# A change to a kernel

A Trainium2 kernel in raw Bass. Each change is traced through the code before it is run; then its result is given, and at the end why.

## The inputs

From the reference program:

~~~python
D_MODEL = 1024
BATCH = 1
SEQ = 1024
DEPTH = 1
MIX_WIDTH = D_MODEL
SB_HEADS = 8
SB_HEAD_DIM = 64
SB_WIDTH = SB_HEADS * SB_HEAD_DIM
SB_SCALE = SB_HEAD_DIM ** -0.5
MLA_HEADS = 4
QK_NOPE = 128
QK_ROPE = 64
V_DIM = 128
Q_LORA = 256
KV_LORA = 128
MLA_WIDTH = MLA_HEADS * V_DIM
MLA_SCALE = (QK_NOPE + QK_ROPE) ** -0.5
ROPE_BASE = 10000.0
IN_COLS = 3 * SB_WIDTH + Q_LORA + KV_LORA + QK_ROPE
D_FF = 4 * D_MODEL
BLOCK_Q = 128
NORM_EPS = 1e-6
_first_inputs = first_inputs
_narrow_inputs = first_inputs
DEPTH_2 = 2
BLOCK = 128
HEAD_DIM = 64
N_HEADS_FOX = 16
N_HEADS_DIL = 16
WIDTH_FOX = N_HEADS_FOX * HEAD_DIM
WIDTH_DIL = N_HEADS_DIL * HEAD_DIM
DIL_PATTERNS = ((128, 1), (512, 4), (2048, 16))
N_HEADS_RET = 4
RET_QK_DIM = 256
RET_V_DIM = 512
RET_CHUNK = 128
ROT_BASE = 10000.0
EPS = 1e-6
NEG = -1e30
N_EVEN = (DEPTH_2 + 1) // 2
N_ODD = DEPTH_2 // 2
EVEN_IN = 4 * WIDTH_FOX + N_HEADS_FOX + 4 * WIDTH_DIL
EVEN_MIX = WIDTH_FOX + WIDTH_DIL
f32 = jnp.float32
def setup_inputs(seed=0):
    out = dict(first_inputs(seed))
    for name, value in second_inputs(seed + 1).items():
        if name != "x":
            out[name + "_2"] = value
    return out
def setup_inputs(seed=0):
    import zlib
    import numpy as np
    out = dict(_drawn_inputs(seed))
    spreads = {}
    factors = {'even_norm_2': 8.0, 'even_b_f_2': 3.947, 'odd_norm_2': 64.0, 'final_norm_2': 7.38}
    for name, (base, spread) in spreads.items():
        noise = np.random.default_rng([zlib.crc32(name.encode()), seed]).standard_normal(out[name].shape)
        drawn = base * np.exp(spread * noise) if base else spread * noise
        out[name] = __import__('jax').numpy.asarray(drawn.astype(out[name].dtype))
    for name, factor in factors.items():
        out[name] = (out[name] * factor).astype(out[name].dtype)
    return out
~~~

## The kernel

This version passes the check below. Parts that the changes do not touch are left out, as marked.

~~~python
from contextlib import ExitStack
import numpy as np
import concourse.bass as bass
from concourse import mybir
ALU = mybir.AluOpType
ACT = mybir.ActivationFunctionType
F32 = mybir.dt.float32
FR = mybir.dt.float32r
BF16 = mybir.dt.bfloat16
I32 = mybir.dt.int32
P = 128
SEQ = 1024
D = 1024
KT = D // P
TT = SEQ // P
HALF = 512
EPS = 1e-6
NEG = -1e30
SB_HEADS, SB_DIM = 8, 64
SB_WIDTH = SB_HEADS * SB_DIM
MLA_HEADS, NOPE, ROPE, V_DIM = 4, 128, 64, 128
Q_LORA, KV_LORA = 256, 128
# ... lines 23 to 29 left out
RET_HEADS, RET_QK, RET_V = 4, 256, 512
# ... lines 31 to 37 left out
    def __init__(self, sem):
        self.sem = sem
        self.base = 0
    def at(self, v):
        return v + self.base
    def close(self, counts):
        self.base += counts
# ... lines 45 to 52 left out
    half = RET_QK // 2
# ... lines 54 to 64 left out
def program(nc, x, positions, attn_norm_g, w_in, q_a_norm_g, w_q_b, kv_a_norm_g, w_kv_b, sb_out_norm_g,
# ... lines 66 to 70 left out
    def allocator(ctx, stage):
        def sb(name, shape, dt=F32):
            return ctx.enter_context(nc.sbuf_tensor(f"{stage}_{name}", shape, dt))
        return sb
    sb0 = allocator(top, "all")
    ps = top.enter_context(nc.psum_tensor("ps", [P, 8, HALF], F32))
# ... lines 77 to 82 left out
    stored = sem("stored")
    squares = sem("squares")
    squares_dve = sem("squares_dve")
    mean_sq = sem("mean_sq")
    ln_done = sem("ln_done")
    root = sem("root")
# ... lines 89 to 91 left out
    hi_done = sem("hi_done")
    lo_done = sem("lo_done")
    w_raw = [sem(f"w_raw{i}") for i in range(5)]
    w_go = sem("w_go")
    w_hi = sem("w_hi")
    w_lo = sem("w_lo")
    w_used = sem("w_used")
    dense_done = sem("dense_done")
    dense_out = sem("dense_out")
# ... lines 101 to 117 left out
    av_done = sem("av_done")
# ... lines 119 to 124 left out
    rot_step = sem("rot_step")
    decayed = sem("decayed")
    pv_done = sem("pv_done")
    stats_done = sem("stats_done")
# ... lines 129 to 132 left out
    step_dve = sem("step_dve")
# ... lines 134 to 162 left out
    UH = sb0("u_hi", [P, KT, SEQ], FR)
    UL = sb0("u_lo", [P, KT, SEQ], FR)
# ... lines 165 to 168 left out
    ones = sb0("ones", [P, P])
    R = sb0("roots_spread", [P, SEQ])
    small = sb0("small", [P, P])
    LATENTS = (Q_LORA + KV_LORA) // P
    NGAIN = 5 * KT + LATENTS
    gain_cols = small[:, 0:NGAIN]
    sums = small[:, NGAIN:NGAIN + 4 * KT].rearrange("p (a t) -> p a t", t=TT)
# ... lines 176 to 182 left out
    flat = lambda g: g.rearrange("a n -> (a n)")
    one = lambda g: g.rearrange("a k n -> (a k) n")
# ... lines 185 to 189 left out
        def _(act):
            load_exp_and_ln()
        @block.sync
        def _(sp):
            sp.sem_inc(stored.sem, 16)
        @block.vector
        def _(dve):
            for m in h_out:
                dve.sem_inc(m.sem, 16)
            dve.sem_inc(head_out.sem, 1)
            dve.sem_inc(y_out.sem, 1)
        @block.gpsimd
        def _(pool):
            nc.gpsimd.memset(ident[:], 0.0).then_inc(step_pool.sem, 1)
            nc.gpsimd.memset(mask_causal[:], 0.0).then_inc(step_pool.sem, 1)
            nc.gpsimd.memset(mask_strict[:], 0.0).then_inc(step_pool.sem, 1)
            nc.gpsimd.memset(ones[:], 1.0)
            pool.wait_ge(step_pool.sem, step_pool.at(3))
            nc.gpsimd.affine_select(out=ident[:], in_=ident[:], compare_op=ALU.not_equal, fill=1.0, base=0,
                                    pattern=[[-1, P]], channel_multiplier=1).then_inc(step_pool.sem, 1)
            nc.gpsimd.affine_select(out=mask_causal[:], in_=mask_causal[:], compare_op=ALU.is_ge, fill=NEG,
                                    base=0, pattern=[[-1, P]], channel_multiplier=1)
            nc.gpsimd.affine_select(out=mask_strict[:], in_=mask_strict[:], compare_op=ALU.is_gt, fill=NEG,
                                    base=0, pattern=[[-1, P]], channel_multiplier=1)
            pool.wait_ge(step_pool.sem, step_pool.at(4))
            nc.gpsimd.tensor_copy(ident16[:], ident[:]).then_inc(step_pool.sem, 1)
# ... lines 216 to 219 left out
    def rstd_chain_act(act, v, ln, r):
        act.wait_ge(mean_sq.sem, mean_sq.at(1))
        nc.scalar.activation(ln, v, ACT.Ln).then_inc(ln_done.sem, 1)
        act.wait_ge(ln_done.sem, ln_done.at(1))
        nc.scalar.activation(r, ln, ACT.Exp, scale=-0.5).then_inc(root.sem, 1)
# ... lines 225 to 240 left out
    def norm_stage(stage, segments, src=None, resident=None, dest=None, in_place=False, hi=None, lo=None, save=None,
                   ahead=None, opening=True, beside=None):
        ctx = ExitStack()
        sb = allocator(ctx, stage)
# ... lines 245 to 254 left out
        ss, v, ln, r, q = (stat[:, i] for i in range(5))
# ... lines 256 to 260 left out
        block = nc.Block()
# ... lines 262 to 286 left out
            def _(pool):
                if ahead is not None:
                    w, per, unit = ahead
                    w_open_pool(pool, w)
                    for u in range(w.slots):
                        w_split(pool, w, 0, per, u, fresh=True)
                if beside is not None:
                    beside(pool)
            @block.scalar
            def _(act):
                for t in range(0, TT, 2):
                    if src is not None:
                        act.wait_ge(tile_in[t // 2].sem, tile_in[t // 2].at(16))
                    if t:
                        act.wait_ge(squares.sem, squares.at(t // 2 * ns))
                    for s, (c0, w, g) in enumerate(segments):
                        nc.scalar.activation(junk[:, c0:c0 + w], xt[:, t, c0:c0 + w], ACT.Square,
                                             accum_out=ss[:, s, t:t + 1]).then_inc(squares.sem, 1)
                rstd_chain_act(act, v, ln, r)
                if turning:
                    for t in range(TT):
                        for g in range(ng):
                            n = ng * t + g
                            act.wait_ge(turned.sem, turned.at(n + 1))
                            nc.scalar.activation(hi[place(t, g)], banks(n), ACT.Copy).then_inc(hi_done.sem, 1)
# ... lines 312 to 354 left out
            def _(pe):
                if ahead is not None:
                    w_open_pe(pe, ahead[0], opening)
                if turning:
                    for t in range(TT):
                        pe.wait_ge(normed.sem, normed.at(t + 1))
                        for g in range(ng):
                            n = ng * t + g
                            if n >= 4:
                                pe.wait_ge(lo_done.sem, lo_done.at(n - 3))
                            for c, k in enumerate(groups[g]):
                                last = nc.tensor.transpose(ps[:, n % 4, c * P:c * P + P],
                                                           xn[:, t % 2, k * P:k * P + P], ident[:])
                            last.then_inc(turned.sem, 1)
# ... lines 369 to 386 left out
    def turn_norm_stage(stage, segments, hi, lo, src=None, resident=None, save=None, ahead=None, opening=True,
                        beside=None, diagonal=None, more=(), idle=(0, 0)):
        ctx = ExitStack()
        sb = allocator(ctx, stage)
# ... lines 391 to 394 left out
        GT_ = TT // 2
# ... lines 396 to 414 left out
        block = nc.Block()
        with block:
# ... lines 417 to 438 left out
            def _(pool):
                if ahead is not None:
                    w, per, unit = ahead
                    w_open_pool(pool, w)
                    pool.wait_ge(normed.sem, normed.at(TT))
                    for u in range(w.slots):
                        w_split(pool, w, 0, per, u, fresh=True)
                if beside is not None:
                    beside(pool)
# ... lines 448 to 478 left out
            def _(dve):
# ... lines 480 to 512 left out
                def diagonals(g):
                    ss, v, ln, r, q = group_stat(g)
# ... lines 515 to 596 left out
    def turn_act(act, gain, twice=False):
        v, ln = roots[:, 2, :], roots[:, 3, :]
# ... lines 599 to 613 left out
        for half in range(2):
            last = nc.scalar.activation(R[:, half * HALF:(half + 1) * HALF], ps[:, ROOT_BANK + half, :], ACT.Copy)
        last.then_inc(spread_out.sem, 1)
    def turn_dve(dve, gain, twice=False):
# ... lines 618 to 641 left out
        if twice:
# ... lines 643 to 647 left out
            nc.vector.tensor_scalar(v, v, 1.0 / D, EPS, ALU.mult, ALU.add).then_inc(turn_mean.sem, 1)
# ... lines 649 to 667 left out
    class Slots:
        def __init__(self, parts):
            self.parts = parts
        def __getitem__(self, at):
# ... lines 672 to 681 stand in the diff
                                          for parts, t in zip((base.raw, base.hi, base.lo) if base else (0, 0, 0),
                                                              (raw, hi, lo)))
    def w_load(sp, w, it, per, u, parts):
        sp.wait_ge(w_lo.sem, w_lo.at(it * per + u + 1))
        for dst, src in parts(w.raw[:, u % w.slots, :]):
            sp.dma_start(dst, src).then_inc(w_raw[u % w.slots].sem, 16)
    def w_open_pool(pool, w):
        pool.sem_inc(w_lo.sem, w.slots)
    def w_open_low(pool):
        pool.sem_inc(w_lo.sem, LOW_UNITS)
    def w_open_pe(pe, w, opening=True):
        pe.sem_inc(w_used.sem, w.slots - (1 if opening else 0))
# ... lines 694 to 697 left out
    def w_split(pool, w, it, per, u, loads=1, fresh=False, narrow=0):
        s = u % w.slots
        uses = per // w.slots
        pool.wait_ge(w_raw[s].sem, w_raw[s].at((it * uses + u // w.slots + 1) * 16 * loads))
        if not fresh:
            pool.wait_ge(w_used.sem, w_used.at(it * per + u + 1))
        pool.sem_inc(w_go.sem, 1)
        raw, hi, lo = w.raw[:, s, :], w.hi[:, s, :], w.lo[:, s, :]
        if u < narrow:
            raw, hi, lo = apart(raw, RET_QK), together(hi, RET_QK), together(lo, RET_QK)
        nc.gpsimd.tensor_copy(hi, raw).then_inc(w_hi.sem, 1)
# ... lines 709 to 712 left out
    def w_close(w, rounds, per, opening=True):
# ... lines 714 to 730 left out
    def w_split_all(pool, w, rounds, per, ahead, narrow=0):
# ... lines 732 to 742 left out
    def turn_ident(dst, times):
        for _ in range(times):
            nc.tensor.transpose(dst, ident[:], ident[:])
    def product(dst, lhs, rhs, first, last, opens=False):
# ... lines 747 to 755 left out
    def dense_unit(w, u, dst, half, opens=False):
        tiles = w_tiles(w, u)
# ... lines 758 to 767 left out
    def out_unit(weight):
        rows = weight.rearrange("(k p) n -> p k n", p=P)
# ... lines 770 to 781 left out
    def ret_unit(weight):
        rows = weight.rearrange("(k p) n -> p k n", p=P)
        qk_w, v_w = RET_HEADS * RET_QK, RET_HEADS * RET_V
        def unit(it, u):
            if u < 4:
                a, base = u % 2, qk_w * (u // 2)
                return lambda raw: [(raw.rearrange("p (k c) -> p k c", c=RET_QK),
                                     rows[:, 4 * a:4 * a + 4, bass.ds(it * RET_QK + base, RET_QK)])]
            if u < 8:
                a = u - 4
                return lambda raw: [(raw.rearrange("p (k c) -> p k c", c=RET_V),
                                     rows[:, 2 * a:2 * a + 2, bass.ds(it * RET_V + 2 * qk_w, RET_V)])]
            return cols(weight, it * RET_V + 2 * qk_w + v_w + (u - 8) * P)
# ... lines 795 to 801 stand in the diff
        ND = 2 * per
        KN, QN, VN, RC, RS = (X[:, i, :] for i in range(5))
        NEXT = (KN, QN, VN)
        QHL, KHH, KLO = (sb(name, [P, 2, SEQ], FR) for name in ("q_hi_lo", "k_hi_hi", "k_lo"))
        V = sb("v", [P, 2, TT, P])
# ... lines 807 to 810 left out
        PT = sb("probsT", [P, RING, HALF])
# ... lines 812 to 822 stand in the diff
        O = ps[:, 6, :]
        DENSE = ps[:, 7, :]
        CYCLES = 8
        NCY = CYCLES * rounds
        STEPS = 3 * CYCLES
# ... lines 828 to 855 left out
        PIECES = [1] * STEPS
        PIECES[2] = PIECES[5] = PIECES[8] = PIECES[20] = 2
        PIECES[9] = PIECES[21] = PIECES[22] = PIECES[23] = 0
# ... lines 859 to 873 left out
        def main(hh):
# ... lines 875 to 880 stand in the diff
            def _(sp):
                sp.dma_start(pos, positions.rearrange("b s -> (b s)").partition_broadcast(P))\
                    .then_inc(step_pos.sem, 16)
                sp.dma_start(rf[:], tables["rope"]).then_inc(step_pos.sem, 16)
                for p in range(1, rounds):
                    for u in range(per):
                        w_load(sp, w, p, per, u, cols(weight, p * P + bases[u]))
                for v, unit in enumerate(low_units + latent_units):
                    w_load(sp, w, rounds + v // per, per, v % per, unit)
            @block.gpsimd
            def _(pool):
                nc.gpsimd.memset(KLO[SB_DIM:P, 0, :].bitcast(F32), 0.0).then_inc(step_pool.sem, 1)
                pool.wait_ge(step_pool.sem, step_pool.at(1))
# ... lines 894 to 911 stand in the diff
                    m = main(hh)
                    n = 2 * (2 * p + hh)
                    pool.wait_ge(dense_out.sem, dense_out.at(ND * p + 2))
# ... lines 915 to 917 left out
                    pool.sem_inc(w_go.sem, 1)
                    nc.gpsimd.tensor_copy(KHH[m, hh, :], KN[m, :]).then_inc(doubled.sem, 1)
# ... lines 920 to 928 left out
                for p in range(1, rounds):
                    split_unit(per * (p + 1))
                    split_keys(p, 0)
                    split_unit(per * (p + 1) + 1)
# ... lines 933 to 941 stand in the diff
                    n, piece = e // 4, e % 4
# ... lines 943 to 945 left out
                    tiles = w_tiles(w, u)
# ... lines 947 to 949 left out
                    if piece == 3:
                        last.then_inc(dense_done.sem, 1)
                def turn_v(p, g):
                    pe.wait_ge(dense_out.sem, dense_out.at(ND * p + ND))
# ... lines 954 to 959 left out
                def scores(long, c):
# ... lines 961 to 965 left out
                        pe.wait_ge(doubled.sem, doubled.at(2 * g + 2))
# ... lines 967 to 972 stand in the diff
                        c1 = max(min(c0 + HALF, n), c0 + 2 * P)
# ... lines 974 to 986 left out
                def weigh(h):
# ... lines 988 to 995 left out
                    for i, j in enumerate(js):
# ... lines 997 to 1002 stand in the diff
# ... lines 1003 to 1008 left out
                for h in range(3 * NCY):
# ... lines 1010 to 1018 left out
                    for e in eighths_at(h):
                        if e % 4 == 0:
                            pe.wait_ge(dense_out.sem, dense_out.at(ND * nxt + e // 4))
                            if e == 0:
                                pe.wait_ge(v_out_dve.sem, v_out_dve.at(2 * nxt))
                        eighth(nxt, e, DENSE)
                    if k == 1:
                        weigh(h - 1)
# ... lines 1027 to 1032 stand in the diff
                    u, half = n // 2, n % 2
# ... lines 1034 to 1040 left out
                    act.wait_ge(dense_done.sem, dense_done.at(ND * p + n + 1))
                    nc.scalar.activation(NEXT[u][:, half * HALF:(half + 1) * HALF], src, ACT.Copy,
                                         scale=SB_DIM ** -0.5 if u == 1 and p < rounds else 1.0)\
                        .then_inc(dense_out.sem, 1)
                def split_of(p, hh, i):
# ... lines 1046 to 1049 left out
                    act.wait_ge(dense_out.sem, dense_out.at(ND * p + 2 + 2 * i))
# ... lines 1051 to 1105 left out
                for h in range(3 * NCY):
# ... lines 1107 to 1125 left out
                    if nxt < rounds:
                        for hh, i in SPLITS.get(s, ()):
# ... lines 1128 to 1136 stand in the diff
                    g = 2 * p + hh
# ... lines 1138 to 1141 left out
                def v_rows(p, g):
                    dve.wait_ge(v_turned.sem, v_turned.at(2 * p + g + 1))
                    nc.vector.tensor_copy(V[:, p % 2, 4 * g:4 * g + 4, :],
                                          DENSE.rearrange("p (t c) -> p t c", c=P)).then_inc(v_out_dve.sem, 1)
                def later(long, c):
# ... lines 1147 to 1158 left out
                    nc.vector.tensor_tensor(r, S, r, ALU.subtract).then_inc(scores_taken.sem, 1)
                def rope_half(n):
                    i, half = divmod(n - 2 * per, 2)
                    at = slice(half * HALF, (half + 1) * HALF)
                    dve.wait_ge(dense_done.sem, dense_done.at(ND * rounds + n + 1))
# ... lines 1164 to 1211 left out
                for h in range(3 * NCY):
# ... lines 1213 to 1224 left out
                    if nxt < rounds:
                        if s == 15:
                            split_lo_of(nxt, 0)
                        if s >= STEPS - 2:
# ... lines 1229 to 1234 stand in the diff
        for n in range(UNITS - per, UNITS):
            w_raw[n % per].close(raw_ready(n))
# ... lines 1237 to 1257 left out
    def even_stage(stage, kinds, rounds, weight, bases, b_f, w, after, X):
        ctx = ExitStack()
        sb = allocator(ctx, stage)
        per = 4
        total = rounds * len(kinds)
        starts = [i * rounds for i in range(len(kinds))]
        QN, KN, VN, GN = (X[:, i, :] for i in range(4))
        NEXT = (QN, KN, VN, GN)
# ... lines 1266 to 1282 left out
        bias = X[:, 6:8, :]
# ... lines 1284 to 1291 left out
        S = [ps[:, 0:2, :].rearrange("p b c -> p (b c)"), ps[:, 2:4, :].rearrange("p b c -> p (b c)")]
        T = [ps[:, 4, :], ps[:, 5, :]]
        O = ps[:, 6, :]
        HALF_BANK = (7, 1, 3, 7, 7, 1, 3, 7)
        ND = 8
# ... lines 1297 to 1299 left out
        first = [0] + ends[:-1]
# ... lines 1301 to 1332 left out
        block = nc.Block()
        with block:
# ... lines 1335 to 1370 left out
            def _(pool):
# ... lines 1372 to 1375 left out
                def split(pair, u):
                    s = u % w.slots
                    pool.wait_ge(w_raw[s].sem, w_raw[s].at((pair * 2 + u // 2 + 1) * 16))
                    pool.wait_ge(dense_done.sem, dense_done.at(ND * pair + 2 * u - 2))
                    pool.sem_inc(w_go.sem, 1)
                    nc.gpsimd.tensor_copy(w.hi[:, s, :], w.raw[:, s, :]).then_inc(w_hi.sem, 1)
                    pool.wait_ge(w_hi.sem, w_hi.at(pair * per + u + 1))
                    nc.gpsimd.tensor_tensor(w.lo[:, s, :], w.raw[:, s, :], w.hi[:, s, :].bitcast(F32),
                                            ALU.subtract).then_inc(w_lo.sem, 1)
# ... lines 1385 to 1918 left out
    def latent_units(q_b, kv_b):
# ... lines 1920 to 1931 left out
        def nope(raw):
# ... lines 1933 to 1942 stand in the diff
        KV_ROOT = r[:, TT:2 * TT]
        QT = Q_LORA // P
# ... lines 1945 to 1950 left out
        def k_cols(h):
            at = slice(h * (NOPE + V_DIM), h * (NOPE + V_DIM) + NOPE)
# ... lines 1953 to 1959 stand in the diff
                JOBS += [("rp", it, half), ("rs", it, half)]
# ... lines 1961 to 1963 left out
        ROPES = [n for n, job in enumerate(JOBS) if job[0] in ("rp", "rs")]
# ... lines 1965 to 1971 stand in the diff
                engine.wait_ge(rot_step.sem, rot_step.at(3 * (i // 2) + i % 2 + 1))
            elif n in ON_ACT:
                engine.wait_ge(dense_out.sem, dense_out.at(ON_ACT.index(n) + 1))
            else:
                engine.wait_ge(part_done.sem, part_done.at(ON_DVE.index(n) + 1))
        def main(hh):
# ... lines 1978 to 1994 stand in the diff
                        last = nc.tensor.matmul(ps[:, SPREAD + t // 4, t % 4 * P:t % 4 * P + P], ones[:],
# ... lines 1996 to 2010 stand in the diff
                    if job == "v":
# ... lines 2012 to 2016 left out
                    else:
                        for k in range(QT):
                            lhs = q_cols(k, j) if job == "qn" else rope_cols(0 if job == "rp" else 1, j, k)
                            last = product(dst, lhs, (CH[:, k, at], CL[:, k, at]), k == 0, k == QT - 1)
# ... lines 2021 to 2032 stand in the diff
                    at = slice(half * HALF, half * HALF + HALF)
                    act.wait_ge(dense_done.sem, dense_done.at(n + 1))
                    if job == "qn":
                        ins = nc.scalar.activation(QN[:, j, at], ps[:, n % BANKS, :], ACT.Copy)
                    else:
                        ins = nc.scalar.activation(V[:, j, :], ps[:, n % BANKS, :], ACT.Copy,
                                                   scale=KV_ROOT[:, j:j + 1])
                    ins.then_inc(dense_out.sem, 1)
                def rope_hi(it):
                    act.wait_ge(rot_step.sem, rot_step.at(6 * it + 6))
                    for hh in range(2):
# ... lines 2044 to 2053 stand in the diff
                        rope_hi(1)
                act.wait_ge(spread_done.sem, spread_done.at(1))
                for half in range(2):
                    nc.scalar.activation(R[:, half * HALF:(half + 1) * HALF], ps[:, SPREAD + half, :], ACT.Copy)\
                        .then_inc(spread_out.sem, 1)
# ... lines 2059 to 2071 stand in the diff
                    at = slice(half * HALF, half * HALF + HALF)
                    n = ROPES[4 * it + 2 * half]
                    b = 6 * it + 3 * half
                    dve.wait_ge(dense_done.sem, dense_done.at(n + 1))
                    nc.vector.tensor_tensor(QR[:, at], ps[:, n % BANKS, :], RC[:, at], ALU.mult)\
                        .then_inc(rot_step.sem, 1)
                    dve.wait_ge(dense_done.sem, dense_done.at(n + 2))
# ... lines 2079 to 2083 left out
                    nc.vector.tensor_tensor(QR[:, at], QR[:, at], TR, ALU.add).then_inc(rot_step.sem, 1)
                def rope_lo(it):
                    for hh in range(2):
                        dve.wait_ge(split_hi.sem, split_hi.at(1 + 2 * it + hh + 1))
                        nc.vector.tensor_tensor(QRP[main(1 - hh), 2 * it + hh, :], QR[main(hh), :],
                                                QRP[main(hh), 2 * it + hh, :].bitcast(F32), ALU.subtract)\
                            .then_inc(split_lo.sem, 1)
# ... lines 2091 to 2100 stand in the diff
                dve.wait_ge(split_hi.sem, split_hi.at(3))
# ... lines 2102 to 2108 left out
                nc.vector.tensor_tensor(KRL, KR[:], KRH.bitcast(F32), ALU.subtract).then_inc(split_lo.sem, 1)
                for n in ON_DVE:
# ... lines 2111 to 2113 left out
                    dve.wait_ge(dense_done.sem, dense_done.at(n + 1))
                    nc.vector.tensor_tensor(KN[:, j, at], ps[:, n % BANKS, :], R[:, at], ALU.mult)\
# ... lines 2116 to 2123 stand in the diff
        spread_out.close(2)
        dense_done.close(len(JOBS))
        dense_out.close(len(ON_ACT))
        part_done.close(len(ON_DVE))
        rot_step.close(12)
# ... lines 2129 to 2141 stand in the diff
        junk, gains = R[:, 0:W], R[:, W:2 * W]
        xn = sb("xn", [P, 2, W])
        sums = sb("sums", [P, 5, TT])
        ss, v, ln, r, q = (sums[:, i, :] for i in range(5))
        SL = ps[:, 0:2, :].rearrange("p b c -> p (b c)")
        SS = ps[:, 2, :]
        T = [ps[:, 3, :], ps[:, 4, :]]
        O = [ps[:, 5, :], ps[:, 6, :]]
        TURN = ps[:, 7, :]
        CYCLES = 4
        NCY = CYCLES * MLA_HEADS
# ... lines 2153 to 2184 left out
        block = nc.Block()
        with block:
            @block.sync
            def _(sp):
                sp.dma_start(bias[:], tables["causal"]).then_inc(table_in.sem, 16)
                sp.dma_start(gains, g_sb.partition_broadcast(P)).then_inc(gain_in.sem, 16)
                of = OM.rearrange("(t p) d -> p t d", p=P)
                for i in range(4):
                    sp.dma_start(x[:, 2 * i:2 * i + 2, :], of[:, 2 * i:2 * i + 2, 0:W]).then_inc(tile_in[i].sem, 16)
# ... lines 2194 to 2417 left out
        raw, hi, lo = w.raw[:, u, :], w.hi[:, u, :], w.lo[:, u, :]
# ... lines 2419 to 2423 left out
    def out_stage(stage, ktiles, weight, residual, X, from_dram, w, ahead, before_loads=None, squared=False, save=None,
                  first_gain=None, following=None, narrow=False):
        ctx = ExitStack()
        sb = allocator(ctx, stage)
        per = ktiles // 2
# ... lines 2429 to 2437 left out
        block = nc.Block()
        with block:
            @block.sync
            def _(sp):
                if first_gain is not None:
                    sp.dma_start(first_gains[:], first_gain.partition_broadcast(P)).then_inc(gain_in.sem, 16)
                w_load_all(sp, w, 2, per, out_unit(weight), ahead)
                if following is not None:
                    sp.wait_ge(w_lo.sem, w_lo.at(2 * per + w.slots))
                    for u in range(w.slots):
                        for dst, src in following(0, u)(w.raw[:, u, :]):
                            sp.dma_start(dst, src).then_inc(w_raw[u].sem, 16)
                if save is not None:
                    rows = save.rearrange("(t p) d -> p t d", p=P)
                    for i in range(4):
                        sp.wait_ge(added.sem, added.at(2 * TT + 2 * i + 2))
                        sp.dma_start(rows[:, 2 * i:2 * i + 2, :], X[:, 2 * i:2 * i + 2, :]).then_inc(saved.sem, 16)
            @block.gpsimd
            def _(pool):
                w_split_all(pool, w, 2, per, ahead)
                if following is not None:
                    pool.wait_ge(w_lo.sem, w_lo.at(2 * per + w.slots))
                    split_following(pool, w, 0, 2 * per, 2 * per + 1, narrow)
# ... lines 2461 to 2545 left out
    def mlp_stage(stage, up, down, h, w, few, save, first_gain, following):
        ctx = ExitStack()
        sb = allocator(ctx, stage)
        GT_ = 4
        rounds = D_FF // (GT_ * P)
        per = 2 * GT_
# ... lines 2552 to 2560 left out
        block = nc.Block()
        with block:
            @block.sync
            def _(sp):
                for u in range(few.slots, w.slots):
                    for dst, src in unit(0, u)(w.raw[:, u, :]):
                        sp.dma_start(dst, src).then_inc(w_raw[u].sem, 16)
                sp.dma_start(first_gains[:], first_gain.partition_broadcast(P)).then_inc(gain_in.sem, 16)
                w_load_all(sp, w, rounds, per, unit, True)
                sp.wait_ge(w_lo.sem, w_lo.at(total + w.slots))
                for u in range(few.slots):
                    for dst, src in following(0, u)(w.raw[:, u, :]):
                        sp.dma_start(dst, src).then_inc(w_raw[u].sem, 16)
                rows = save.rearrange("(t p) d -> p t d", p=P)
                for i in range(4):
                    sp.wait_ge(added.sem, added.at(4 + 16 * (rounds - 1) + TT + 2 * i + 2))
                    sp.dma_start(rows[:, 2 * i:2 * i + 2, :], h[:, 2 * i:2 * i + 2, :]).then_inc(saved.sem, 16)
# ... lines 2578 to 2717 left out
    def retention_stage(stage, weight, w, after, X):
        ctx = ExitStack()
        sb = allocator(ctx, stage)
        per = 12
# ... lines 2722 to 2725 left out
        rows = sb("rows", [P, 2, SEQ])
# ... lines 2727 to 2729 left out
        V = sb("v", [P, TT, RET_V])
# ... lines 2731 to 2738 left out
        S = [ps[:, 0:2, :].rearrange("p b c -> p (b c)"), ps[:, 2:4, :].rearrange("p b c -> p (b c)")]
        block = nc.Block()
        with block:
            @block.sync
            def _(sp):
                sp.dma_start(COS[:], tables["ret_cos"]).then_inc(gain_in.sem, 16)
                sp.dma_start(SIN[:], tables["ret_sin"]).then_inc(gain_in.sem, 16)
                w_load_all(sp, w, RET_HEADS, per, ret_unit(weight), True)
                sp.wait_ge(w_lo.sem, w_lo.at(RET_HEADS * per + w.slots))
                for u in range(w.slots):
                    for dst, src in after(0, u)(w.raw[:, u, :]):
                        sp.dma_start(dst, src).then_inc(w_raw[u].sem, 16)
                sp.wait_ge(stored.sem, stored.at(16 * 2))
                rows_load(sp, ROWS)
# ... lines 2753 to 3020 left out
        stats_done.close(3 * TT * R_)
        newton.close(4 * TT * R_)
# ... lines 3023 to 3031 stand in the diff
    residual = ExitStack()
# ... lines 3033 to 3046 stand in the diff
    KRH, KRL = UL[:, 4, :], UL[:, 5, :]
    mla = ExitStack()
    sbm = allocator(mla, "latent0")
# ... lines 3050 to 3058 stand in the diff
                    hi=UH[:, KT // 2:, :], lo=UL[:, KT // 2:, :], ahead=(w, KT // 2, out_unit(one(w_o))), idle=(10, 14))
    out_stage("wo", KT, one(w_o), x2, X, False, w, True, squared=True, following=mlp_unit(one(w_up), one(w_down)))
    held, w4 = weights_for("mlp", 4, w)
# ... lines 3062 to 3094 left out
~~~

## The check

Each version is built for the chip and then run in the instruction-level simulator with its race detector on. The run must end, and the outputs must be finite and agree with the reference within bounds. A version can fail by a data race, a semaphore race, a deadlock, NaN or inf, wrong values, a read of memory that it has not written, or a refusal by the build. The simulator fills memory that was never written with NaN and refuses most reads of bytes that still belong to an earlier tile. The race detector takes semaphore waits and drains, with what follows from them, as order. Queue order serves between TensorE's matmuls and transposes, except in the row-tile case below; on another engine it does not order a compute instruction's write after an earlier compute instruction's read, whatever the distance. It also counts as data races, when nothing orders them, two engines on one PSUM bank and 32-partition quadrant, reads included; two matmuls from different row tiles of one tiling mode into one bank and quadrant; and two Pool instructions in which different Q7 cores both read or both write the same 16 partitions, the cores being counted from each operand's start partition. A wait on an engine's compute instruction covers its earlier compute instructions. Most reads of SBUF or PSUM bytes last written under another tensor's name are refused, padding included.

## Change 1, to the kernel above

~~~diff
--- before.py
+++ after.py
@@ -672,10 +672,10 @@
             rows, s, columns = at
             return self.parts[s][rows, columns]
     class Weights:
-        def __init__(self, sb, slots, base=None):
+        def __init__(self, sb, slots, base=None, sb_raw=None):
             old = base.slots if base else 0
             self.slots = slots
-            raw = sb("w_raw", [P, slots - old, SEQ])
+            raw = (sb_raw or sb)("w_raw", [P, slots - old, SEQ])
             hi = sb("w_hi", [P, slots - old, SEQ], FR)
             lo = sb("w_lo", [P, slots - old, SEQ], FR)
             self.raw, self.hi, self.lo = (Slots((parts.parts if base else []) + [t[:, s, :] for s in range(slots - old)])
@@ -795,7 +795,12 @@
         return unit
     LOW_UNITS = 5
     LATENT_UNITS = 3
-    def stick_stage(stage, rounds, weight, bases, w, low_units, latent_units, latent_kv, X, KR):
+    EARLY = 2
+    LATENT_PIECES = [(0, 0), (1, 0), (0, 1), (1, 1), (2, 0), (2, 1)]
+    def latent_gain(k):
+        return gain_cols[:, 5 * KT + k:5 * KT + k + 1]
+    SUMS_AT = slice(3 * P, 3 * P + LATENTS * TT)
+    def stick_stage(stage, rounds, weight, bases, w, low_units, latent_units, X, KR, CH, CL, PIECES_OF):
         ctx = ExitStack()
         sb = allocator(ctx, stage)
         per = 3
@@ -812,11 +817,13 @@
         Y = X[:, 7, :].rearrange("p (t c) -> p t c", t=TT)
         rf = sb("rf", [P, 2])
         TMP = sb("rope_part", [P, HALF])
+        SQ = V[:, 0, :, :].rearrange("p t c -> p (t c)")
         ang, turns = ZL[:, 0, :], ZL[:, 1, :]
         A, B = RL[:, 0, :], RL[:, 1, :]
         pos = PL[:, 0, :].bitcast(I32)
         UNITS = per * rounds + LOW_UNITS + LATENT_UNITS
         ROPE_HALVES = range(2 * per, 2 * LOW_UNITS)
+        QT = Q_LORA // P
         SL = [ps[:, 0:2, :].rearrange("p b c -> p (b c)"), ps[:, 2:4, :].rearrange("p b c -> p (b c)")]
         SS = ps[:, 4, :]
         T = ps[:, 5, :]
@@ -875,6 +882,15 @@
             return slice(hh * SB_DIM, (hh + 1) * SB_DIM)
         def following(h):
             return h // STEPS + 1
+        def piece_hi(act, k, half):
+            at = slice(half * HALF, half * HALF + HALF)
+            nc.scalar.activation(CH[:, k, at], NEXT[k][:, at], ACT.Copy, scale=latent_gain(k)).then_inc(hi_done.sem, 1)
+        def piece_lo(dve, i, k, half):
+            at = slice(half * HALF, half * HALF + HALF)
+            dve.wait_ge(hi_done.sem, hi_done.at(i + 1))
+            nc.vector.scalar_tensor_tensor(out=CL[:, k, at], in0=NEXT[k][:, at], scalar=latent_gain(k),
+                                           in1=CH[:, k, at].bitcast(F32), op0=ALU.mult, op1=ALU.subtract)\
+                .then_inc(lo_done.sem, 1)
         block = nc.Block()
         with block:
             @block.sync
@@ -894,18 +910,16 @@
                 nc.gpsimd.memset(KLO[0:SB_DIM, 1, :].bitcast(F32), 0.0).then_inc(step_pool.sem, 1)
                 pool.wait_ge(step_pool.sem, step_pool.at(2))
                 done = [per]
-                def split(n, hi, lo):
+                def split_unit(n):
+                    pool.wait_ge(dense_done.sem, dense_done.at(2 * (n - per) + 2))
                     pool.wait_ge(w_raw[n % per].sem, w_raw[n % per].at(raw_ready(n)))
-                    raw = w.raw[:, n % per, :]
+                    raw, hi, lo = w.raw[:, n % per, :], w.hi[:, n % per, :], w.lo[:, n % per, :]
                     pool.sem_inc(w_go.sem, 1)
                     nc.gpsimd.tensor_copy(hi, raw).then_inc(w_hi.sem, 1)
                     done[0] += 1
                     pool.wait_ge(w_hi.sem, w_hi.at(done[0]))
                     nc.gpsimd.tensor_tensor(lo, raw, hi.bitcast(F32), ALU.subtract).then_inc(w_lo.sem, 1)
                     pool.wait_ge(w_lo.sem, w_lo.at(done[0] + w.slots))
-                def split_unit(n):
-                    pool.wait_ge(dense_done.sem, dense_done.at(2 * (n - per) + 2))
-                    split(n, w.hi[:, n % per, :], w.lo[:, n % per, :])
                 def split_keys(p, hh):
                     if p >= rounds:
                         return
@@ -933,9 +947,16 @@
                     split_keys(p, 1)
                     split_unit(per * (p + 1) + 2)
                 first = per * (rounds + 1)
-                for n in (first, first + 1, first + 3, first + 4):
+                for n in (first, first + 1):
                     split_unit(n)
-                split(first + 2, *latent_kv)
+                pool.wait_ge(dense_out.sem, dense_out.at(ND * rounds + ND))
+                pool.wait_ge(av_done.sem, av_done.at(STEPS * (rounds - 1)))
+                for k in range(LATENTS):
+                    if k:
+                        pool.wait_ge(stats_done.sem, stats_done.at(k))
+                    nc.gpsimd.tensor_tensor(SQ, NEXT[k], NEXT[k], ALU.mult).then_inc(squares.sem, 1)
+                for n in (first + 3, first + 4):
+                    split_unit(n)
             @block.tensor
             def _(pe):
                 def eighth(p, e, dst):
@@ -967,6 +988,8 @@
                     before = c - 2 if long else c - 1
                     if before >= 0:
                         pe.wait_ge(scores_taken.sem, scores_taken.at(index(long, before) + 1))
+                    if not long and c >= NCY - QT:
+                        sums(c - (NCY - QT))
                     qt = rows_of(long, c)
                     S, at, n = scores_of(long, c), slice(qt * P, qt * P + P), width(long, c)
                     for c0 in range(0, n, HALF):
@@ -997,6 +1020,13 @@
                         last = nc.tensor.matmul(O[:, at:at + SB_DIM], PT[:, h % RING, i * P:i * P + P],
                                                 V[:, p % 2, j, main(hh)], start=j == 0, stop=j == qt)
                     last.then_inc(av_done.sem, 1)
+                def sums(k):
+                    pe.wait_ge(squares.sem, squares.at(k + 1))
+                    for t in range(TT):
+                        at = SUMS_AT.start + k * TT + t
+                        last = nc.tensor.matmul(SS[:, at:at + 1], SQ[:, t * P:t * P + P], ones[:, 0:1],
+                                                start=True, stop=True)
+                    last.then_inc(stats_done.sem, 1)
                 for e in range(4 * ND):
                     eighth(0, e, ps[:, e // 4, :])
                 pe.wait_ge(dense_out.sem, dense_out.at(ND))
@@ -1027,6 +1057,8 @@
                     if nxt < rounds and h % STEPS >= STEPS - 2:
                         turn_v(nxt, h % STEPS - (STEPS - 2))
                 weigh(3 * NCY - 1)
+                sums(QT)
+                turn_ident(T[:, 0:P], 8)
             @block.scalar
             def _(act):
                 def take_half(p, n, src):
@@ -1128,9 +1160,11 @@
                             split_of(nxt, hh, i)
                     if s == 3 and h >= STEPS:
                         store(h // STEPS - 1)
+                act.wait_ge(dense_done.sem, dense_done.at(ND * rounds + 2 * LOW_UNITS))
+                for k, half in PIECES_OF[:EARLY]:
+                    piece_hi(act, k, half)
                 rows_out(NCY - 1)
                 store(rounds - 1)
-                act.wait_ge(stored.sem, stored.at(32 * rounds))
             @block.vector
             def _(dve):
                 def split_lo_of(p, hh):
@@ -1229,6 +1263,9 @@
                             v_rows(nxt, s - (STEPS - 2))
                         if s == STEPS - 1:
                             split_lo_of(nxt, 1)
+                for i, (k, half) in enumerate(PIECES_OF[:EARLY]):
+                    piece_lo(dve, i, k, half)
+        squares.close(LATENTS)
         w_lo.close(UNITS + w.slots)
         w_used.close(w.slots)
         w_hi.close(UNITS)
@@ -1933,10 +1970,9 @@
             v = raw.rearrange("p (k h c) -> p k h c", k=2, c=NOPE)
             return [(v[:, k, :, :], of[:, k, :, 0:NOPE]) for k in range(2)]
         return [lambda raw: [(raw, kv_b)], rope, nope]
-    def heads_stage(stage, C, CH, CL, rope_w, nope_w, kv_w, KR, RC, RS, QR, TR, QN, KN, QRP, KRH, KRL, V):
+    def heads_stage(stage, C, CH, CL, rope_w, nope_w, kv_raw, kv_w, KR, RC, RS, QR, TR, QN, KN, QRP, KRH, KRL, V):
         ctx = ExitStack()
         sb = allocator(ctx, stage)
-        SQ = sb("squares", [P, LATENTS, SEQ])
         stat = sb("stat", [P, 3, 2 * TT])
         v, ln, q = (stat[:, i, :] for i in range(3))
         r = latent_roots
@@ -1953,7 +1989,7 @@
             return tuple(W_[:, at] for W_ in kv_w)
         def v_cols(W_):
             return W_.rearrange("p (h c) -> p h c", c=NOPE + V_DIM)[:, :, NOPE:]
-        PIECES = [(0, 0), (1, 0), (0, 1), (1, 1), (2, 0), (2, 1)]
+        PIECES = LATENT_PIECES
         JOBS = []
         for it in range(2):
             for half in range(2):
@@ -1965,7 +2001,7 @@
         ON_ACT = [n for n, job in enumerate(JOBS) if job[0] in ("qn", "v")]
         ON_DVE = [n for n, job in enumerate(JOBS) if job[0] == "kn"]
         BANKS = 5
-        SPREAD, SUMS = 5, 7
+        SPREAD, SUMS = 5, ps[:, 4, SUMS_AT]
         def wait_taken(engine, n):
             if n in ROPES:
                 i = ROPES.index(n)
@@ -1978,17 +2014,15 @@
             return slice(hh * ROPE, (hh + 1) * ROPE)
         block = nc.Block()
         with block:
+            @block.gpsimd
+            def _(pool):
+                pool.wait_ge(w_raw[(LOW_UNITS + 3 * SB_HEADS // 2) % 3].sem, w_raw[(LOW_UNITS + 3 * SB_HEADS // 2) % 3].at(0))
+                pool.sem_inc(w_go.sem, 1)
+                nc.gpsimd.tensor_copy(kv_w[0], kv_raw).then_inc(w_hi.sem, 1)
+                pool.wait_ge(w_hi.sem, w_hi.at(0))
+                nc.gpsimd.tensor_tensor(kv_w[1], kv_raw, kv_w[0].bitcast(F32), ALU.subtract).then_inc(w_lo.sem, 1)
             @block.tensor
             def _(pe):
-                def sums_of_squares():
-                    pe.wait_ge(squares.sem, squares.at(LATENTS))
-                    for s, tiles in enumerate((range(QT), range(QT, LATENTS))):
-                        for t in range(TT):
-                            for k in tiles:
-                                last = nc.tensor.matmul(ps[:, SUMS, s * TT + t:s * TT + t + 1],
-                                                        SQ[:, k, t * P:t * P + P], ones[:, 0:1],
-                                                        start=k == tiles[0], stop=k == tiles[-1])
-                    last.then_inc(stats_done.sem, 1)
                 def spread():
                     pe.wait_ge(turn_scaled.sem, turn_scaled.at(TT))
                     for t in range(TT):
@@ -1996,15 +2030,16 @@
                                                 R[:, t * P:t * P + P], start=True, stop=True)
                     last.then_inc(spread_done.sem, 1)
                 for n, (job, j, half) in enumerate(JOBS):
-                    if n == 4:
-                        sums_of_squares()
                     if n == ON_DVE[0]:
                         spread()
+                    if n == BANKS - 1:
+                        pe.wait_ge(mean_sq.sem, mean_sq.at(1))
                     if n >= BANKS:
                         wait_taken(pe, n - BANKS)
                     dst = ps[:, n % BANKS, :]
                     at = slice(half * HALF, half * HALF + HALF)
                     if job in ("kn", "v"):
+                        pe.wait_ge(w_lo.sem, w_lo.at(0))
                         pe.wait_ge(lo_done.sem, lo_done.at(len(PIECES)))
                     else:
                         pe.wait_ge(lo_done.sem, lo_done.at(2 * half + 2))
@@ -2021,12 +2056,11 @@
                     last.then_inc(dense_done.sem, 1)
             @block.scalar
             def _(act):
-                for k, half in PIECES:
+                for k, half in PIECES[EARLY:]:
                     at = slice(half * HALF, half * HALF + HALF)
-                    nc.scalar.activation(CH[:, k, at], C[:, k, at], ACT.Copy,
-                                         scale=gain_cols[:, 5 * KT + k:5 * KT + k + 1]).then_inc(hi_done.sem, 1)
-                for k in range(LATENTS):
-                    nc.scalar.activation(SQ[:, k, :], C[:, k, :], ACT.Square).then_inc(squares.sem, 1)
+                    nc.scalar.activation(CH[:, k, at], C[:, k, at], ACT.Copy, scale=latent_gain(k))\
+                        .then_inc(hi_done.sem, 1)
+                rstd_chain_act(act, v, ln, r)
                 nc.scalar.activation(KRH, KR[:], ACT.Copy).then_inc(split_hi.sem, 1)
                 def take(n):
                     job, j, half = JOBS[n]
@@ -2044,10 +2078,6 @@
                         nc.scalar.activation(QRP[main(hh), 2 * it + hh, :], QR[main(hh), :], ACT.Copy)\
                             .then_inc(split_hi.sem, 1)
                 rope_hi(0)
-                act.wait_ge(mean_sq.sem, mean_sq.at(1))
-                nc.scalar.activation(ln, v, ACT.Ln).then_inc(ln_done.sem, 1)
-                act.wait_ge(ln_done.sem, ln_done.at(1))
-                nc.scalar.activation(r, ln, ACT.Exp, scale=-0.5).then_inc(root.sem, 1)
                 for i, n in enumerate(ON_ACT[:2 * MLA_HEADS]):
                     take(n)
                     if i == 2:
@@ -2059,13 +2089,21 @@
                 act.wait_ge(newton.sem, newton.at(4))
                 for n in ON_ACT[2 * MLA_HEADS:]:
                     take(n)
+                act.wait_ge(stored.sem, stored.at(0))
             @block.vector
             def _(dve):
-                for i, (k, half) in enumerate(PIECES):
+                dve.wait_ge(stats_done.sem, stats_done.at(LATENTS))
+                nc.vector.tensor_scalar(q[:, 0:TT], SUMS[:, 0:TT], 1.0 / Q_LORA, EPS, ALU.mult, ALU.add)                    .then_inc(step_dve.sem, 1)
+                nc.vector.tensor_scalar(v[:, TT:2 * TT], SUMS[:, QT * TT:LATENTS * TT], 1.0 / KV_LORA, EPS, ALU.mult,
+                                        ALU.add)
+                dve.wait_ge(step_dve.sem, step_dve.at(1))
+                nc.vector.scalar_tensor_tensor(out=v[:, 0:TT], in0=SUMS[:, TT:QT * TT], scalar=1.0 / Q_LORA,
+                                               in1=q[:, 0:TT], op0=ALU.mult, op1=ALU.add).then_inc(mean_sq.sem, 1)
+                for i, (k, half) in enumerate(PIECES[EARLY:]):
                     at = slice(half * HALF, half * HALF + HALF)
-                    dve.wait_ge(hi_done.sem, hi_done.at(i + 1))
+                    dve.wait_ge(hi_done.sem, hi_done.at(EARLY + i + 1))
                     nc.vector.scalar_tensor_tensor(out=CL[:, k, at], in0=C[:, k, at],
-                                                   scalar=gain_cols[:, 5 * KT + k:5 * KT + k + 1],
+                                                   scalar=latent_gain(k),
                                                    in1=CH[:, k, at].bitcast(F32), op0=ALU.mult, op1=ALU.subtract)\
                         .then_inc(lo_done.sem, 1)
                 def rope(it, half):
@@ -2091,10 +2129,6 @@
                 rope(0, 0)
                 rope(0, 1)
                 rope_lo(0)
-                dve.wait_ge(stats_done.sem, stats_done.at(1))
-                nc.vector.tensor_scalar(v[:, 0:TT], ps[:, SUMS, 0:TT], 1.0 / Q_LORA, EPS, ALU.mult, ALU.add)
-                nc.vector.tensor_scalar(v[:, TT:2 * TT], ps[:, SUMS, TT:2 * TT], 1.0 / KV_LORA, EPS, ALU.mult,
-                                        ALU.add).then_inc(mean_sq.sem, 1)
                 rstd_chain_dve(dve, v, r, q)
                 nc.vector.tensor_scalar(Q_SCALE, r[:, 0:TT], MLA_SCALE, None, ALU.mult)
                 nc.vector.tensor_scalar(NEG_Q_SCALE, r[:, 0:TT], -MLA_SCALE, None, ALU.mult)
@@ -2116,8 +2150,8 @@
                         .then_inc(part_done.sem, 1)
         hi_done.close(len(PIECES))
         lo_done.close(len(PIECES))
-        squares.close(LATENTS)
-        stats_done.close(1)
+        step_dve.close(1)
+        stats_done.close(LATENTS)
         rstd_close()
         turn_scaled.close(TT)
         spread_done.close(1)
@@ -2129,13 +2163,12 @@
         split_hi.close(5)
         split_lo.close(5)
         ctx.close()
-    def latent_stage(stage, QN, KN, QRP, KRH, KRL, V, rows, x, g_sb):
+    def latent_stage(stage, QN, KN, QRP, KRH, KRL, V, rows, x, g_sb, bias):
         ctx = ExitStack()
         sb = allocator(ctx, stage)
         PL, PS = sb("probs_long", [P, 2, SEQ]), sb("probs_short", [P, 2, HALF])
         RING = 3
         PT = sb("probsT", [P, RING, HALF])
-        bias = sb("bias", [P, SEQ])
         stat = sb("stat", [P, 4, MLA_HEADS * TT])
         top_, nb, tot, inv = (stat[:, i, :] for i in range(4))
         W = SB_WIDTH
@@ -3023,9 +3056,9 @@
         stored.close(16 * R_)
         rows_close()
         ctx.close()
-    def weights_for(stage, slots, base=None):
+    def weights_for(stage, slots, base=None, raw_ctx=None):
         ctx = ExitStack()
-        return ctx, Weights(allocator(ctx, stage), slots, base)
+        return ctx, Weights(allocator(ctx, stage), slots, base, raw_ctx and allocator(raw_ctx, stage))
     bases = [SB_WIDTH, 0, 2 * SB_WIDTH]
     even_bases = [[i * WIDTH for i in range(4)], [DIL_BASE + i * WIDTH for i in range(4)]]
     kept, few = weights_for("kept", 2)
@@ -3033,14 +3066,16 @@
     X = residual.enter_context(nc.sbuf_tensor("residual_1", [P, TT, D], F32))
     rope_rows = ExitStack()
     KR = rope_rows.enter_context(nc.sbuf_tensor("k_rope", [P, SEQ], F32))
-    held, w = weights_for("sb", 3, few)
+    held, w = weights_for("sb", 3, few, rope_rows)
     turn_norm_stage("n1", [(0, D, flat(attn_norm_g))], src=x2, hi=UH, lo=UL, ahead=(w, 3, pair_unit(one(w_in), bases)),
                opening=False, more=((D, flat(mlp_norm_g)), (D, final_norm_g), (D, flat(even_norm)), (D, flat(odd_norm)),
                      (Q_LORA, flat(q_a_norm_g)), (KV_LORA, flat(kv_a_norm_g))))
     latent_kv = UH[:, LATENTS, :], UL[:, LATENTS, :]
+    CH, CL = UH[:, 0:LATENTS, :], UL[:, 0:LATENTS, :]
     stick_stage("sb", SB_HEADS // 2, one(w_in), bases, w, low_rank_units(one(w_in)),
-                latent_units(one(w_q_b), one(w_kv_b)), latent_kv, X, KR)
+                latent_units(one(w_q_b), one(w_kv_b)), X, KR, CH, CL, LATENT_PIECES)
     held.close()
+    kv_raw = w.raw[:, 2, :]
     w = few
     RC, RS, QR, TR = (X[:, i, :] for i in range(3, 7))
     QRP = UH[:, KT // 2:, :]
@@ -3050,9 +3085,9 @@
     QN = sbm("qn", [P, MLA_HEADS, SEQ])
     KN = sbm("kn", [P, MLA_HEADS, SEQ])
     V = sbm("v", [P, TT, MLA_HEADS * V_DIM])
-    heads_stage("heads", X[:, 0:LATENTS, :], UH[:, 0:LATENTS, :], UL[:, 0:LATENTS, :], (w.hi[:, 0, :], w.lo[:, 0, :]),
-                (w.hi[:, 1, :], w.lo[:, 1, :]), latent_kv, KR, RC, RS, QR, TR[:, 0:HALF], QN, KN, QRP, KRH, KRL, V)
-    latent_stage("mla", QN, KN, QRP, KRH, KRL, V, X[:, :, SB_WIDTH:], X[:, :, 0:SB_WIDTH], flat(sb_out_norm_g))
+    heads_stage("heads", X[:, 0:LATENTS, :], CH, CL, (w.hi[:, 0, :], w.lo[:, 0, :]),
+                (w.hi[:, 1, :], w.lo[:, 1, :]), kv_raw, latent_kv, KR, RC, RS, QR, TR[:, 0:HALF], QN, KN, QRP, KRH, KRL, V)
+    latent_stage("mla", QN, KN, QRP, KRH, KRL, V, X[:, :, SB_WIDTH:], X[:, :, 0:SB_WIDTH], flat(sb_out_norm_g), KR)
     mla.close()
     rope_rows.close()
     turn_norm_stage("no", [(0, SB_WIDTH, flat(mla_out_norm_g))], resident=X[:, :, SB_WIDTH:],
~~~

### Trace

1. Inventory, in diff order.
 - `Weights` takes `sb_raw`, so the raw part can live in another context.
 - `EARLY`, `LATENT_PIECES`, `latent_gain` and `SUMS_AT` (columns 384 to 407) appear; the `stick_stage` signature changes.
 - `SQ` aliases `V[:, 0]`; `QT` = 2.
 - `piece_hi` and `piece_lo` write CH/CL (UH/UL rows 0 to 2) with `hi_done`/`lo_done`.
 - Pool: unit 17 is no longer split in the stage; three squares are added on `squares`.
 - PE: `sums(k)` into bank 4, on `stats_done`; eight identity transposes into bank 5 at the end.
 - ACT: two early pieces; the `stored` wait leaves. DVE: two early low pieces. `squares.close(3)`.
 - `heads_stage`: Pool splits `kv_raw`; the old sums and squares go; DVE forms the mean first, with `step_dve`; ACT takes `rstd_chain_act`; the `stored` wait lands here; closes change.
 - `latent_stage` gets KR as `bias`; the raw part of `sb` joins `rope_rows`.

2. Unit counts. UNITS = 3*4+5+3 = 20. Pool now splits 15, 16, then 18, 19. Does skipping 17 starve a load? `w_load` for unit n waits for `w_lo` at n+1, of which 3 come from the opening. Unit 17 needs splits through 14, 18 through 15, 19 through 16. None needs 17 split. `split_unit(18)` waits `dense_done` 32 and `split_unit(19)` waits 34; PE makes 24+10 = 34. `done` counts splits rather than units, reaching 17 after unit 16 and 19 at the end, so the `w_hi` and `w_lo` waits match.

3. The postponed split. `w_lo.close(UNITS + w.slots)` advances 23 while 22 increments have happened; `w_hi.close(20)` follows 19. In heads, `w_hi.at(0)` and `w_lo.at(0)` are met only by the new Pool instructions, one each. The raw index is (5+12)%3 = 2, and `w_raw[2]` closed on `raw_ready(17)`, so `at(0)` means that load landed. PE waits `w_lo.at(0)` before "kn" and "v", the only jobs using `kv_w`. The split is ordered.

4. Lifetime of `kv_raw`. `w.raw[:, 2, :]` is the third part, the `sb` tensor itself, entered in `rope_rows`. `held.close()` frees only hi and lo, and `rope_rows.close()` comes after `mla.close()`, so closes nest. An ExitStack is truthy, so `raw_ctx and ...` gives the allocator. Heads loses 12 KiB of squares and keeps 4 KiB; latent loses a 4 KiB bias and keeps 4 KiB. No space grows.

5. SQ over V. Rounds 0 to 3 use `V[:, p % 2]`; the last use of half 0 is p=2. Pool waits `av_done.at(72)`, which is 24*3, all weighs of rounds 0 to 2. `v_rows` writes only for nxt up to 3, that last one into half 1. First trip: k=0 writes, PE waits `squares` 1, reads, and increments `stats_done` to 1. Middle: k=1 waits 1. Last: k=2 waits 2. Single buffering is closed by those waits. The source waits `dense_out` 24+6 = 30, the six latent halves. Earlier Pool reads of KN starting at partition 64 use other cores; the intervening `w_hi` and `w_lo` waits of `split_unit` order them.

6. Deadlock on `sums(0)`? It precedes the short scores of c=30, late in the fourth round. Pool needs `dense_done` 26 and 28, `dense_out` 30 and `av_done` 72. Weigh 71 is long issued. The exact `eighths_at` schedule for the last round is left out; 40 eighths over 24 steps put half 5 (e up to 23) about step 14, before that point on any even spread. `sums(2)` runs after the loop and depends only on Pool.

7. Bank 4. Before c=30 PE waits `scores_taken` for c=29, so the reader of the bank has finished; likewise c=31. The scores of c=30 and c=31 must not reach column 384. Widths come from `rows_of`, left out. The floor in `c1` is 256 columns. A fall of short rows to qt 1 and 0 gives 256 at most; qt 2 gives 384, still clear; only qt 3 in one of the last two cycles would overwrite. The printed lines do not show that. The Trainium skill says a start flag clears bits over the bank and not data, so earlier sums survive the score matmuls. `sums(2)` follows the last weigh, whose probabilities derive from the scores read.

8. Early pieces. ACT waits `dense_done` 34, so every PE read of UH/UL is finished. ACT's reading of its own NEXT writes needs more than queue order: PE waited `dense_out` 24+e//4 before each half, so 34 implies those writes completed. DVE waits `hi_done` i+1 and inherits the same order. Heads continues at EARLY+i+1, with PE thresholds 2, 4 and 6 on `lo_done`; counts reach 6, closed by 6.

9. Tail of stick. `turn_ident` writes bank 5 after weigh 95, which needed the copies out of T. ACT no longer waits for the last store; its source is Y = X[:, 7], and heads uses only X rows 0 to 6. The wait `stored.at(0)` at the end of heads covers OM and Y before latent reads OM and overwrites X.

10. Mean in heads. DVE waits `stats_done.at(3)`; that base did not move in stick and closes by 3 here. Each instruction reads one PSUM tensor. q is written, then `step_dve` 1 is awaited, then v[:, 0:8] = s1/256 + (s0/256 + eps); the KV columns are 16:24. `mean_sq` on the last covers the earlier ones. PE waits `mean_sq` before n=4, which is bank 4, so DVE reads and PE writes there do not meet. `rstd_chain_act` sits before KRH and `rope_hi(0)`; DVE's mean needs nothing from heads ACT, so no cycle forms. Later writes of q follow `root`, hence `mean_sq`.

11. KR as bias. The last KR reads are in heads; the causal table is loaded in the next block, same tensor name, same [P, SEQ] F32 shape. Nothing later reads the rope key from KR, since KRH and KRL hold it.

12. Weighing. The riskiest new access is `sums(k)` placing results in the short-score bank at column 384 while two score tiles remain; `scores_taken` and the `mean_sq` wait before n=4 close its ordering, and the width rests on left-out lines. Nothing printed leads to a failure, so the forecast is a pass.

Verdict before the run: it passes the check (chance of passing: 77 in 100).

### Result

The version passed the check. It also gave the right result on a Trainium2 chip.

## Why change 1 passed

A near version failed with a data race:

~~~text
PsumBankConflict: PSUM bank conflict (core 0): PE WRITE(ps) and the earlier DVE READ(ps) both use PSUM bank 7, partitions 0-31, and nothing orders them: the earlier instruction is DVE instruction #274 and engine PE is only synchronized with DVE instructions through #273.
Prior Instruction I-4312 : DVE TensorTensor wait:S[rot_step]>=1 out=[dt.float32@sb_rope_part_set:[[512, 128], [1, 512]]] in=[dt.float32@ps_set+3584:[[4096, 128], [1, 512]], dt.float32@residual_1_set+4608:[[8192, 128], [1, 512]]] op=AluOpType.mult  update:S[dense_out]++1
[cut]
~~~

From that version to this one:

~~~diff
--- before.py
+++ after.py
@@ -1059,5 +1059,5 @@
                 weigh(3 * NCY - 1)
                 sums(QT)
-                turn_ident(DENSE[:, 0:P], 8)
+                turn_ident(T[:, 0:P], 8)
             @block.scalar
             def _(act):
~~~

The place most easily broken is the end of the stage on PE: after `sums(QT)`, eight identity transposes run, and nothing printed directly before them waits on DVE's work in the last rope halves. In the near version they wrote `DENSE[:, 0:P]`, bank 7. The message names the pair: a PE write against a DVE `TensorTensor` that reads bank 7 into `sb_rope_part` and increments `dense_out`, with PE synchronised only through the DVE instruction before it. That read is likely the last rope half's, since in the last round PE waits `dense_out` only before starting a later half in DENSE and none follows.

In the passing version `turn_ident(T[:, 0:P], 8)` writes bank 5, `T = ps[:, 5, :]`. `weigh(3 * NCY - 1)` stands before it on PE, with only `sums(QT)` between; its matmuls take `PT`, the transposed probabilities, so the copies out of T have likely finished before it; the waits inside `weigh` are left out.

The rule, that two engines on one bank and quadrant must be ordered, is in the check and in the message; the Trainium skill's PSUM page states the same hazard by bank and quadrant, reads included. The other new bank use, the sums in bank 4, is held by `scores_taken` before the score writes, by the last weigh before `sums(QT)` and by `mean_sq` before heads job 4.

The trace in hindsight. The forecast was right. Step 9 decided it: bank 5 after weigh 95, "which needed the copies out of T"; those waits are left out, so it rested partly on inference. It did not ask why T and not DENSE, the point the near version shows.

The sizes in step 4 recount: three rows of 4 KiB are 12 KiB. Step 6 guessed the eighths schedule and step 7 the short-row widths; the pass settles both for the simulator. Recounts agree: 20 units, `dense_done` 34, `dense_out` 30, `av_done` 72, `w_lo` 22 then 23, columns 384 to 407.

To carry over. When PE work is added at a stage's end, name the last reader of its destination PSUM bank on every other engine and find the PE wait that covers that very instruction, not the one before it.
